# A change to a kernel

A Trainium2 kernel in raw Bass. Each change is traced through the code before it is run; then its result is given, and at the end why.

## The inputs

From the reference program:

~~~python
D_MODEL = 1024
BATCH = 1
SEQ = 512
DEPTH = 2
CTX_LEN = 256
GRID_W = 64
BLOCK = 128
WINDOW = 128
ROPE_BASE = 10000.0
EPS = 1e-6
N_MOD = 6
D_FF = 4 * D_MODEL
A_HEADS = 4
A_HEAD_DIM = D_MODEL // 8
A_WIDTH = A_HEADS * A_HEAD_DIM
A_GATES = 4 * A_HEADS
B_HEADS = 8
B_KV_HEADS = 2
B_HEAD_DIM = D_MODEL // 16
B_WIDTH = B_HEADS * B_HEAD_DIM
B_KV_WIDTH = B_KV_HEADS * B_HEAD_DIM
AB_IN = 4 * A_WIDTH + A_GATES + B_WIDTH + 2 * B_KV_WIDTH
AB_OUT = A_WIDTH + B_WIDTH
C_HEADS = 8
C_KV_HEADS = 2
C_HEAD_DIM = D_MODEL // 8
C_WIDTH = C_HEADS * C_HEAD_DIM
C_KV_WIDTH = C_KV_HEADS * C_HEAD_DIM
C_IN = C_WIDTH + 2 * C_KV_WIDTH
D_MIX = D_MODEL
HEAD_DIM = 64
A_WIDTH_2 = A_HEADS * HEAD_DIM
A_CHUNK = 128
B_DK = 64
B_DV = 64
B_WIDTH_2 = B_HEADS * B_DV
B_CONV = 4
B_CHUNK = 64
C_HEADS_2 = 4
C_DK = 32
C_DV = 64
C_KEY = C_HEADS_2 * C_DK
C_WIDTH_2 = C_HEADS_2 * C_DV
C_RANK = 16
C_TAU = 16.0
C_CHUNK = 64
D_FF_2 = 2816
ALPHA = (2.0 * DEPTH) ** 0.25
EPS_2 = 1e-5
def setup_inputs(seed=0):
    out = dict(first_inputs(seed))
    for name, value in second_inputs(seed + 1).items():
        if name != "x":
            out[name + "_2"] = value
    return out
def setup_inputs(seed=0):
    import zlib
    import numpy as np
    out = dict(_drawn_inputs(seed))
    spreads = {}
    factors = {'norm1_g': 3.129,
     'mlstm_norm_g': 8.0,
     'swa_q_norm_g': 8.0,
     'swa_k_norm_g': 8.0,
     'swa_sink': 8.0,
     'c_q_norm_g': 8.0,
     'c_k_norm_g': 8.0,
     'sgu_ln_g_2': 8.0,
     'sgu_ln_b_2': 57.543,
     'sgu_b_2': 3.502,
     'gdn_norm_g_2': 2.838,
     'gla_gate_b_2': 8.0,
     'gla_norm_g_2': 5.131}
    for name, (base, spread) in spreads.items():
        noise = np.random.default_rng([zlib.crc32(name.encode()), seed]).standard_normal(out[name].shape)
        drawn = base * np.exp(spread * noise) if base else spread * noise
        out[name] = __import__('jax').numpy.asarray(drawn.astype(out[name].dtype))
    for name, factor in factors.items():
        out[name] = (out[name] * factor).astype(out[name].dtype)
    return out
~~~

## The kernel

This version passes the check below. Parts that the changes do not touch are left out, as marked.

~~~python
from contextlib import ExitStack
import numpy as np
import concourse.bass as bass
from concourse import mybir
F32 = mybir.dt.float32
F32R = mybir.dt.float32r
ALU = mybir.AluOpType
ACT = mybir.ActivationFunctionType
AX = mybir.AxisListType.X
P = 128
D = 1024
KD = D // P
CTX = 256
SEQ = 512
TOK = CTX + SEQ
NT = TOK // P
NCT = CTX // P
NLT = SEQ // P
# ... lines 19 to 42 left out
SECOND = [("m_ge", 128), ("sel", 1024), ("selp", 512), ("m_gla", 128), ("bd_gla", 256),
# ... lines 44 to 46 left out
    for name, cols in names:
# ... lines 48 to 51 left out
FIRST_AT, N_FIRST = offsets(FIRST)
SECOND_AT, N_SECOND = offsets(SECOND)
# ... lines 54 to 86 left out
def ftiles(w, cols, kt=KD):
# ... lines 88 to 102 left out
def ttiles(w, cols, kt=KD):
# ... lines 104 to 132 left out
        self.sem = sem
# ... lines 134 to 138 left out
    def next(self, who, step=1):
        self.seen[who] = self.seen.get(who, 0) + step
        return self.seen[who]
# ... lines 142 to 147 left out
        self.first = 0
# ... lines 149 to 155 left out
def program(nc, xT_d, vec_d, shared_d, first_d, second_d, gup_d, sguw_d, sgub_d, crow_d, ada_d, w_d, out_d):
    with ExitStack() as ctx:
        def sb(name, cols):
            return ctx.enter_context(nc.sbuf_tensor(name, [P, cols], F32))
        def signal(name):
            return Signal(ctx.enter_context(nc.semaphore(name)))
# ... lines 162 to 165 left out
        XH = ctx.enter_context(nc.sbuf_tensor("XH", [P, 2 * KD, TOK], F32))
        X, H = XH[:, 0:KD, :], XH[:, KD:2 * KD, :]
# ... lines 168 to 174 left out
        con2 = sb("con2", max(N_FIRST, N_SECOND))
        mods = ctx.enter_context(nc.sbuf_tensor("mods", [P, 2, 2, 48], F32))
        amul = ctx.enter_context(nc.sbuf_tensor("amul", [P, 2, 2, 2, 8], F32))
        cs = ctx.enter_context(nc.sbuf_tensor("cs", [P, 8, 2], F32))
        small = sb("small", 160)
        PS = ctx.enter_context(nc.psum_tensor("PS", [P, 8, 512], F32))
        def V(name, i=0, n=1):
            return vec[:, VOFF[name][0] + i:VOFF[name][0] + i + n]
        def C(name, i=0, n=P):
            if name in SHARED_AT:
                return con[:, SHARED_AT[name] + i:SHARED_AT[name] + i + n]
            at = FIRST_AT[name] if name in FIRST_AT else SECOND_AT[name]
            return con2[:, at + i:at + i + n]
        def area(at, *dims, of=arena):
            n = int(np.prod(dims))
            assert at + n <= ARENA, (at, n)
            a = of[:, at:at + n]
            if len(dims) == 2:
                return a.rearrange("p (a b) -> p a b", a=dims[0])
            if len(dims) == 3:
                return a.rearrange("p (a b c) -> p a b c", a=dims[0], b=dims[1])
            return a
# ... lines 197 to 200 left out
        small_loaded = signal("sgu_loaded")
# ... lines 202 to 210 left out
        dve_step = signal("dve_step")
# ... lines 212 to 225 left out
        def a_link(act, ins):
            ins.then_inc(act_step.sem, 1)
            act.wait_ge(act_step.sem, act_step.next("act"))
        def v_link(dve, ins):
            ins.then_inc(dve_step.sem, 1)
            dve.wait_ge(dve_step.sem, dve_step.next("dve"))
# ... lines 232 to 502 left out
        def split_dve(src, second, segs):
            def fn(dve):
                for k in range(KD):
                    for lo, hi in segs:
                        split_input(dve, src, second, k, lo, hi)
                    split_ahead(dve, k, 3)
            return fn
        def copy_act(dst, scale=1.0):
# ... lines 511 to 523 left out
        scratch = sb("scratch", 512)
        diags = scratch
        rstd = sb("rstd", 512)
        mean = sb("mean", 512)
        ada_extra = sb("ada_extra", 512)
        silu_ctx = sb("silu_ctx", D)
# ... lines 530 to 606 left out
        def modulate(l, n):
            def affine(act, k, lo, hi):
                for s, a, b in streams(lo, hi):
                    ins = nc.scalar.activation(H[:, k, a:b], H[:, k, a:b], ACT.Identity,
                                               bias=mods[:, l, s, 24 * n + k:24 * n + k + 1], scale=amul[:, l, s, n, k:k + 1])
                return ins
            return affine
        def layer_norm_affine(name, l):
            def affine(act, k, lo, hi):
                return nc.scalar.activation(X[:, k, lo:hi], H[:, k, lo:hi], ACT.Identity, bias=V(name + "_b", 8 * l + k),
                                            scale=V(name + "_g", 8 * l + k))
# ... lines 618 to 665 left out
        def head_norm(items, at):
            sq = [area(at + 512 * i, 512) for i in range(HSQ)]
            rs = [area(at + 512 * (HSQ + i), 512) for i in range(HRS)]
            per = -(-len(items) // -(-len(items) // HRS))
            def width(it):
                return it[0].shape[-1]
            def act_fn(act):
                for g in range(0, len(items), per):
                    group = range(g, min(g + per, len(items)))
                    for i in group:
                        if i >= HSQ:
                            act.wait_ge(hn_sum.sem, hn_sum.at("act", i - HSQ))
                        nc.scalar.activation(sq[i % HSQ][:, 0:width(items[i])], items[i][0], ACT.Square).then_inc(hn_sq.sem, 1)
                    for i in group:
                        act.wait_ge(hn_sum.sem, hn_sum.at("act", i))
                        if i >= HRS:
                            act.wait_ge(hn_done.sem, hn_done.at("act", i - HRS))
                        it = items[i]
                        ins = nc.scalar.activation(rs[i % HRS][:, 0:width(it)], PS[:, i % 8, 0:width(it)], ACT.Ln, bias=V(it[4]), scale=it[3])
                    a_link(act, ins)
                    for i in group:
                        r = rs[i % HRS][:, 0:width(items[i])]
                        nc.scalar.activation(r, r, ACT.Exp, scale=-0.5).then_inc(hn_std.sem, 1)
                hn_sum.advance("act", len(items))
                hn_done.advance("act", len(items))
            def pe_fn(pe):
                for i, it in enumerate(items):
                    pe.wait_ge(hn_sq.sem, hn_sq.at("pe", i))
                    if i >= 8:
                        pe.wait_ge(hn_std.sem, hn_std.at("pe", i - 8))
                    pe.matmul(PS[:, i % 8, 0:width(it)], C(it[2]), sq[i % HSQ][:, 0:width(it)], start=True, stop=True).then_inc(hn_sum.sem, 1)
                hn_sq.advance("pe", len(items))
                hn_std.advance("pe", len(items))
            def dve_fn(dve):
                for i, (src, dst, _, _, _, gain, extra) in enumerate(items):
                    r = rs[i % HRS][:, 0:src.shape[-1]]
                    dve.wait_ge(hn_std.sem, hn_std.at("dve", i))
                    ins = nc.vector.scalar_tensor_tensor(out=dst, in0=src, scalar=gain, in1=r, op0=ALU.mult, op1=ALU.mult)
                    if extra is not None:
                        v_link(dve, ins)
                        ins = nc.vector.tensor_tensor(dst, dst, extra, ALU.mult)
                    ins.then_inc(hn_done.sem, 1)
                hn_std.advance("dve", len(items))
            return pe_fn, act_fn, dve_fn
# ... lines 710 to 731 left out
        def attention(groups, scale, p_at, pt_at, by_diagonal):
# ... lines 733 to 779 left out
                                ins = pe.transpose(turned_ps, p_tile, C("ident"))
# ... lines 781 to 810 left out
                            nc.vector.tensor_scalar(diag(u), C("ident"), col(u, 5), None, ALU.mult).then_inc(at_n.sem, 1)
# ... lines 812 to 817 left out
            def act_fn(act):
                for i in range(n + 4):
# ... lines 820 to 828 left out
                    if 2 <= i < n + 2:
# ... lines 830 to 837 left out
                        nc.scalar.activation(turned[gi % 2][:, 0:kt, j * P:j * P + P], src, ACT.Copy).then_inc(at_tc.sem, 1)
# ... lines 839 to 878 left out
        def split_hidden(h_hi, h, h_lo):
            def post(dve, o, lo, hi):
                dve.wait_ge(evac[o.who].sem, o.freed)
                v_link(dve, high_part(h_hi(lo, hi), h(lo, hi)))
                nc.vector.tensor_tensor(h_lo(lo, hi), h(lo, hi), h_hi(lo, hi).bitcast(F32), ALU.subtract).then_inc(hidden_ready.sem, 1)
# ... lines 884 to 929 left out
        def gates_act(act):
# ... lines 931 to 934 left out
            nc.scalar.activation(T1, T1, ACT.Ln, bias=V("one")[0:64]).then_inc(gate_act.sem, 1)
# ... lines 936 to 939 left out
        def gates_dve(dve):
# ... lines 941 to 951 left out
            nc.vector.tensor_tensor(g_, g_, F_, ALU.subtract).then_inc(gate_rows.sem, 1)
# ... lines 953 to 982 left out
        def mlstm_pe(pe):
# ... lines 984 to 1000 left out
            for n, (i, s) in enumerate(STEPS):
# ... lines 1002 to 1009 left out
                for d in range(2):
                    a, b, _ = reach(d, s, lo, hi)
                    for u in range(a // P, b // P):
                        first = 0 if d == 0 or lo else u
                        last = lo // P + u if d == 0 else hi // P - 1
# ... lines 1015 to 1017 left out
        def mlstm_act(act):
# ... lines 1019 to 1023 left out
            for n, (i, s) in enumerate(STEPS):
# ... lines 1025 to 1029 left out
                for d in range(2):
                    a, b, q = reach(d, s, lo, hi)
                    bias = gt[:, s, d, h:h + 1]
# ... lines 1033 to 1084 left out
        def mlstm_out_act(act):
            rs = small[:, 136:160]
            a_link(act, nc.scalar.activation(rs, rs, ACT.Ln, bias=V("eps1"), scale=1.0 / P))
            nc.scalar.activation(rs, rs, ACT.Exp, scale=-0.5).then_inc(mo_std.sem, 1)
# ... lines 1089 to 1094 left out
        def mlstm_out_dve(dve):
# ... lines 1096 to 1101 left out
            for h in range(4):
                rows = qa[:, h, :].rearrange("p (t c) -> p t c", c=P)
                nc.vector.tensor_tensor(rows, rows, row_sq[:, h, :].unsqueeze(2).to_broadcast([P, NT, P]), ALU.mult).then_inc(mo_ht.sem, 1)
# ... lines 1105 to 1168 left out
        up_, vp_ = area(0, 2, 512), area(1024, 2, 512)
        qkv = area(2048, 12, 512)
        zp = area(8192, 4, 512)
        de, be = area(10240, 512), area(10752, 512)
        qg, kg = area(11264, 512), area(11776, 512)
        rg = area(12288, 2, 512)
        gl = area(13312, 512)
        vg = area(13824, 4, 256)
        ktok, vtok = area(14848, 4, 512), area(16896, 4, 512)
        SC = 14848
        XL = X[:, :, CTX:TOK]
        Y = H[:, :, CTX:TOK]
# ... lines 1181 to 1220 left out
        def conv_act(t):
            def late(act):
                act.wait_ge(cv.sem, cv.next("act"))
                nc.scalar.activation(qkv[:, t, :], area(SC + 2048 + 512 * (t % 4), 512), ACT.Silu).then_inc(cv_done.sem, 1)
            return late
        def in_plan(l):
            dsts = [up_[:, 0, :], up_[:, 1, :], vp_[:, 0, :], vp_[:, 1, :]] + [qkv[:, m, :] for m in range(12)] \
                + [zp[:, m, :] for m in range(4)] + [be, de, qg, kg, rg[:, 0, :], rg[:, 1, :], gl]
            t = []
            for i, d in enumerate(dsts):
                if i < 4:
                    t.append(ftile(x_x, LAT, "act", func_act(to_lat(d), ACT.Gelu_apprx_tanh)))
                elif i < 16:
                    t.append(ftile(x_x, LAT, "act", copy_act(to_lat(d)), post=conv_dve(l, i - 4), late=conv_act(i - 4)))
                elif i < 20 or i in (24, 25):
                    t.append(ftile(x_x, LAT, "act", func_act(to_lat(d), ACT.Silu)))
                else:
                    t.append(ftile(x_x, LAT, "dve", copy_dve(to_lat(d))))
            t.append(ttile(x_x, range(NCT, NT), 2, "act", copy_act(lambda lo, hi: vg[:, lo // P - NCT, :])))
            return together(t, 4)
        def mix_plan():
# ... lines 1242 to 1246 left out
            banks.first = 2
            tiles = with_sums([ftile(x_x, LAT, "dve", ev_for(m)) for m in range(KD)], "mean")
            banks.first = 0
# ... lines 1250 to 1272 stand in the diff
            pe.wait_ge(sg_sq.sem, sg_sq.next("pe"))
            for t in range(2):
                ins = pe.matmul(PS[:, 1, :], C("ones"), sq2[:, t, :], start=(t == 0), stop=(t == 1))
            ins.then_inc(sg_t.sem, 1)
            pe.wait_ge(sg_v.sem, sg_v.next("pe"))
            for n in range(NLT):
                for t in range(2):
# ... lines 1280 to 1391 stand in the diff
        kbeta = area(19968, 4, 512)
        (gr_exp, gr_rows, gr_r4, gr_t, gr_tc, gr_kv) = (signal(n) for n in (
            "gdn_gate_exps", "gdn_row_args", "gdn_rows", "gdn_rows_turned", "gdn_rows_token_major", "gdn_kv_turned"))
        def rows_act(act, l):
# ... lines 1396 to 1401 left out
            nc.scalar.activation(small[0:8, 56:57], V("a_log", l)[0:8], ACT.Exp).then_inc(gr_exp.sem, 1)
# ... lines 1403 to 1405 left out
            nc.scalar.activation(R4[64:72, :], s1, ACT.Exp).then_inc(gr_r4.sem, 1)
            act.wait_ge(gr_t.sem, gr_t.next("act"))
            nc.scalar.activation(R4T, PS[:, 0, :].rearrange("p (a b) -> p a b", a=4), ACT.Copy).then_inc(gr_tc.sem, 1)
        def rows_dve(dve, l):
            r = de[0:8]
            s0, s1 = rstd[0:8, :], mean[0:8, :]
            v_link(dve, nc.vector.memset(R4, 0.0))
            dve.wait_ge(gr_exp.sem, gr_exp.next("dve"))
            v_link(dve, nc.vector.scalar_tensor_tensor(out=s0, in0=r, scalar=0.0, in1=s0, op0=ALU.max, op1=ALU.add))
            v_link(dve, nc.vector.tensor_scalar(s0, s0, small[0:8, 56:57], -1.0, ALU.mult, ALU.mult))
            v_link(dve, nc.vector.tensor_tensor_scan(r, C("rs128", 0, 512)[0:8], s0, 0.0, ALU.mult, ALU.add))
            r3 = r.rearrange("p (c t) -> p c t", t=P)
            nc.vector.tensor_tensor(s1.rearrange("p (c t) -> p c t", t=P), r3[:, :, P - 1:P].to_broadcast([8, 4, P]), r3,
                                    ALU.subtract).then_inc(gr_rows.sem, 1)
# ... lines 1420 to 1449 left out
            def chunk(self, n):
                return self.all[:, n // 2, P * (n % 2):P * (n % 2) + P]
# ... lines 1452 to 1458 stand in the diff
            return XH[rows, 2 * h + n // 2, P * (n % 2) + cols.start:P * (n % 2) + cols.stop]
        def lt_blocks(q):
            return XH[quad(q), :, 0:CTX].rearrange("p k (a t) -> p t k a", a=2)[:, 32 * q:32 * q + 32, :, :]
        def lt_cols(rows, heads, cols):
            return XH[rows, 2 * heads.start:2 * heads.stop, 0:CTX].rearrange("p k (a t) -> p k a t", a=2)[:, :, :, cols]
        def half(h):
            return slice(64 * (h % 2), 64 * (h % 2) + 64)
# ... lines 1466 to 1480 stand in the diff
                pe.matmul(PS[:, 0, :], C("selp", P * p)[0:8], R4[0:8, :], start=True, stop=True).then_inc(so_beta.sem, 1)
                for s in range(2):
# ... lines 1483 to 1493 left out
                        ins = pe.matmul(PS[:, 2 + 4 * s, P * n:P * n + P], qkv[half(s), 4 + p, P * n:P * n + P],
                                        kbeta[half(s), p, P * n:P * n + P], start=True, stop=True)
# ... lines 1496 to 1501 stand in the diff
                    h, n, i = 4 * g + m // 4, m % 4, 16 * g + m
                    pe.matmul(PS[quad(1), g, 32 * m:32 * m + 32], lt(h, n, quad(0), quad(1)), X64[quad(0), i, 0:32], start=True, stop=True)
                    ins = pe.matmul(PS[quad(3), 2 + g, 32 * m:32 * m + 32], lt(h, n, quad(2), quad(3)), X64[quad(2), i, 0:32],
# ... lines 1505 to 1520 left out
            for r in range(4):
# ... lines 1522 to 1524 left out
                for m in range(8):
                    ins = pe.matmul(PS[TOP, r, 64 * m:64 * m + 64], lt(2 * r + m // 4, m % 4, LOW, TOP), X64[LOW, 8 * r + m, :],
                                    start=True, stop=True)
                ins.then_inc(so_z.sem, 1)
# ... lines 1529 to 1538 stand in the diff
                    nc.scalar.activation(Y32[quad(q), 16 * g:16 * g + 16, :], PS[quad(q), q - 1 + g, :].rearrange("p (m c) -> p m c", m=16),
                                         ACT.Copy).then_inc(so_yc.sem, 1)
            for g in range(2):
                act.wait_ge(so_off.sem, so_off.next("act"))
                nc.scalar.activation(X64[quad(1), 16 * g:16 * g + 16, 0:32], PS[quad(1), 4 + g, :].rearrange("p (m c) -> p m c", m=16),
                                     ACT.Copy, scale=-1.0).then_inc(so_offa.sem, 1)
            for r in range(4):
                act.wait_ge(so_z.sem, so_z.next("act"))
                if r >= 2:
                    act.wait_ge(so_top.sem, so_top.at("act", r - 2))
# ... lines 1549 to 1558 stand in the diff
                dve.wait_ge(so_in.sem, so_in.next("dve"))
# ... lines 1560 to 1566 left out
                for s in range(2):
                    A, products = pt_of(2 * p + s).all, [PS[:, i + 4 * s, :].rearrange("p (a b) -> p a b", a=2) for i in (2, 3)]
                    dve.wait_ge(so_exp.sem, so_exp.next("dve"))
# ... lines 1570 to 1589 stand in the diff
                for q in (0, 2):
                    nc.vector.tensor_scalar(lt_cols(quad(q), slice(4 * g, 4 * g + 4), slice(32 * q + 32, 32 * q + 64)),
                                            PS[quad(q), 4 + q + g, :].rearrange("p (k a c) -> p k a c", k=8, a=2), -1.0, None,
                                            ALU.mult).then_inc(so_offv.sem, 1)
            for r in range(4):
                dve.wait_ge(so_top.sem, so_top.next("dve"))
                nc.vector.tensor_scalar(lt_cols(LOW, slice(2 * r, 2 * r + 2), TOP), PS[LOW, 4 + r, :].rearrange("p (k a c) -> p k a c", k=4, a=2),
# ... lines 1597 to 1604 stand in the diff
            "rec_exp_rows", "rec_exp_spread", "rec_qk_decayed", "rec_total_spread", "rec_total_exp", "rec_k_product", "rec_rest", "rec_solved",
            "rec_u", "rec_update", "rec_state", "rec_outputs"))
        def rec_pe(pe):
# ... lines 1608 to 1614 left out
            for p in range(4):
                if p >= 2:
                    pe.wait_ge(re_qd.sem, re_qd.next("pe"))
                pe.matmul(PS[:, 1 + p % 2, :], C("selp", P * p)[0:8], egx[0:8, :], start=True, stop=True).then_inc(re_eg.sem, 1)
            pe.wait_ge(re_gtx.sem, re_gtx.at("pe", 0))
            for n in range(4):
                cols = slice(P * n, P * n + P)
# ... lines 1622 to 1637 left out
                for h in range(8):
                    ins = pe.matmul(PS[half(h), 4 + h // 2, cols], uu[:, 64 * h:64 * h + 64], pt_of(h).chunk(n), start=(n == 0), stop=True,
                                    skip_group_check=True)
# ... lines 1641 to 1644 left out
        def rec_act(act):
            nc.scalar.activation(egx[0:8, :], de[0:8, :], ACT.Exp).then_inc(re_eg0.sem, 1)
            act.wait_ge(re_gt.sem, re_gt.next("act"))
            nc.scalar.activation(gtot, PS[:, 0, 0:16].rearrange("p (q n) -> p q n", q=4), ACT.Exp).then_inc(re_gtx.sem, 1)
            for n in range(4):
# ... lines 1650 to 1652 left out
                nc.scalar.activation(uu, PS[:, 3 if n == 0 else 2, :], ACT.Copy).then_inc(re_u.sem, 1)
            re_o.advance("act", 4)
        def rec_dve(dve):
# ... lines 1656 to 1660 left out
            for n in range(4):
                if n >= 1:
                    dve.wait_ge(re_w.sem, re_w.next("dve"))
                    nc.vector.tensor_tensor(rr, vtok[:, n, :], PS[:, 0, :], ALU.subtract).then_inc(re_r.sem, 1)
                if n < 3:
# ... lines 1666 to 1670 left out
                    else:
                        nc.vector.tensor_tensor(S, S, gtot[:, :, n:n + 1].to_broadcast([P, 4, P]), ALU.mult)
                        v_link(dve, nc.vector.tensor_tensor(tS, update, blocks_of, ALU.mult))
                        nc.vector.tensor_tensor(S, S, tS, ALU.add).then_inc(re_sn.sem, 1)
# ... lines 1675 to 1681 stand in the diff
        def second_loads(l):
            def fn(act):
# ... lines 1684 to 1689 stand in the diff
        stages = []
        def add(pe=None, act=None, dve=None, barrier=True):
            stages.append((pe, act, dve, barrier))
        def add_gemm(tiles, before=None):
            tiles[0]["input_ready"] = (xlo_ready, Fresh.need)
            def act_fn(e):
                if before:
                    before(e)
                gemm_evac(e, "act", tiles)
            add(lambda e: gemm_pe(e, tiles), act_fn, lambda e: gemm_evac(e, "dve", tiles), barrier="sums" not in tiles[-1])
        class Norms:
            affine = 0
        def add_norm(segs, eps, centred, affine, summed=True, before=None, last=False):
# ... lines 1703 to 1707 left out
            add(None if summed else lambda e: norm_pe(e, segs),
                lambda e: norm_act(e, segs, eps, centred, affine, summed), dve_fn, barrier=last)
# ... lines 1710 to 1728 left out
        add_gemm(c_plan(), before=rope_act)
# ... lines 1730 to 1735 left out
        add_gemm(mlp_plans(1, LAT))
        add_split(X, True, LAT)
# ... lines 1738 to 1752 stand in the diff
            add_gemm(ffn_plans(l))
            add_norm(LAT, "eps2", True, layer_norm_affine("ln3", l), last=(l == 1))
# ... lines 1755 to 1777 left out
        def _(pool):
            for n in Splits.order:
                slot = n % RING
                pool.wait_ge(hi_ready.sem, n - RAW_SLABS + 1)
                nc.gpsimd.tensor_tensor(ring_lo[:, slot, :, :], ring[:, slot, :, :], ring_hi[:, slot, :, :].bitcast(F32),
                                        ALU.subtract).then_inc(lo_ready.sem, 1)
        @block.sync
        def _(sp):
# ... lines 1786 to 1791 left out
            for k in range(KD):
                sp.wait_ge(affine_done.sem, Norms.affine - KD + k + 1)
                sp.dma_start(out_d[P * k:P * k + P, :], X[:, k, CTX:TOK]).then_inc(stored.sem, 16)
            sp.wait_ge(stage.sem, 3 * sum(barrier for _, _, _, barrier in stages))
            sp.wait_ge(stored.sem, 16 * KD)
def kernel(**inputs):
# ... lines 1798 to 1808 left out
    packed = dict(
# ... lines 1810 to 1817 left out
        gdn_g=np.tile(a["gdn_norm_g_2"], (1, 2)).T, gla_gb=columns(a["gla_gate_b_2"]), gla_g=np.tile(a["gla_norm_g_2"], (1, 2)).T,
# ... lines 1819 to 1840 left out
    shared, first, second = consts()
    arrays = dict(
        xT=np.concatenate([a["ctx"][0], a["x"][0]], 0).T, vec=vec, shared=shared, first=first, second=second,
        gup=a["gla_gate_up_2"], sguw=a["sgu_w_2"].transpose(0, 3, 1, 2), sgub=a["sgu_b_2"].reshape(2, 512), crow=crow, ada_later=ada_later,
        weights=w_all)
    nc = bacc.Bacc("TRN2", target_bir_lowering=False, num_devices=1)
    ins, args = {}, []
# ... lines 1848 to 1855 left out
~~~

## The check

Each version is built for the chip and then run in the instruction-level simulator with its race detector on. The run must end, and the outputs must be finite and agree with the reference within bounds. A version can fail by a data race, a semaphore race, a deadlock, NaN or inf, wrong values, a read of memory that it has not written, or a refusal by the build. The simulator fills memory that was never written with NaN and refuses most reads of bytes that still belong to an earlier tile. The race detector takes semaphore waits and drains, with what follows from them, as order. Queue order serves between TensorE's matmuls and transposes, except in the row-tile case below; on another engine it does not order a compute instruction's write after an earlier compute instruction's read, whatever the distance. It also counts as data races, when nothing orders them, two engines on one PSUM bank and 32-partition quadrant, reads included; two matmuls from different row tiles of one tiling mode into one bank and quadrant; and two Pool instructions in which different Q7 cores both read or both write the same 16 partitions, the cores being counted from each operand's start partition. A wait on an engine's compute instruction covers its earlier compute instructions. Most reads of SBUF or PSUM bytes last written under another tensor's name are refused, padding included.

## Change 1, to the kernel above

~~~diff
--- before.py
+++ after.py
@@ -1250,23 +1250,27 @@
             return together(tiles, 4)
         sg_mean, sg_sq, sg_std, sg_v, sg_t, sg_tc, sg_z, sg_w = (signal(n) for n in (
             "sgu_centred", "sgu_squares", "sgu_std", "sgu_v_normed", "sgu_v_turned", "sgu_v_token_major", "sgu_mixed", "sgu_w_masked"))
-        wsT = area(SC, 4, P)
-        bs_row = area(SC + 512, 512)
-        gup = area(SC + 1024, P)
-        vt = area(SC + 1536, 4, 256)
-        sq2 = area(SC + 2560, 2, 512)
-        def sgu_act(act):
-            act.wait_ge(sg_mean.sem, sg_mean.next("act"))
-            for t in range(2):
-                ins = nc.scalar.activation(sq2[:, t, :], vp_[:, t, :], ACT.Square)
-            ins.then_inc(sg_sq.sem, 1)
-            act.wait_ge(sg_t.sem, sg_t.next("act"))
-            a_link(act, nc.scalar.activation(rstd[:], PS[:, 1, :], ACT.Ln, bias=V("eps2"), scale=1.0 / 256))
-            nc.scalar.activation(rstd[:], rstd[:], ACT.Exp, scale=-0.5).then_inc(sg_std.sem, 1)
-            act.wait_ge(sg_t.sem, sg_t.next("act"))
-            nc.scalar.activation(vt[:, 0:2, :], PS[:, 2, :].rearrange("p (a b) -> p a b", a=2), ACT.Copy)
-            nc.scalar.activation(vt[:, 2:4, :], PS[:, 3, :].rearrange("p (a b) -> p a b", a=2), ACT.Copy).then_inc(sg_tc.sem, 1)
-        def sgu_pe(pe):
+        wsT = con2[:, N_SECOND:N_SECOND + 4 * P].rearrange("p (a b) -> p a b", a=4)
+        bs_row = scratch
+        gup = ada_extra[:, 0:P]
+        sq2 = Y[:, 6:8, :]
+        def vt(n, cols):
+            return Y[:, 6 + n // 2, 256 * (n % 2) + cols.start:256 * (n % 2) + cols.stop]
+        bc, e1, e2, kdec = (area(4096 + 512 * i, 512) for i in range(4))
+        pTg = area(4096, 4, 512)
+        Sg = area(6144, 8, 256)
+        kdt = area(10752, 4, P)
+        gtg = small[:, 48:56]
+        (ga_low, ga_arg, ga_log, ga_cum, ga_exp, ga_prod, ga_kt, ga_ktc, ga_s, ga_pt, ga_st, ga_state, ga_o) = (signal(n) for n in (
+            "gla_gate_product", "gla_gate_arg", "gla_gate_log", "gla_decay_sums", "gla_decays", "gla_decayed_qk", "gla_k_turned",
+            "gla_k_token_major", "gla_scores", "gla_scores_masked", "gla_updates", "gla_states", "gla_outputs"))
+        GS = (4, 5, 2, 3)
+        UPDATE_BANKS = ((6, 7), (2, 3))
+        def update_bank(c):
+            return PS[:, UPDATE_BANKS[c % 2][c // 4], 256 * (c // 2 % 2):256 * (c // 2 % 2) + 256]
+        def units_pe(pe, l):
+            pe.wait_ge(small_loaded.sem, 64 + 48 * l)
+            pe.matmul(PS[:, 4, :], gup[0:16, :], gl[0:16, :], start=True, stop=True).then_inc(ga_low.sem, 1)
             for t in range(2):
                 ins = pe.matmul(PS[:, 0, :], C("ones"), vp_[:, t, :], start=(t == 0), stop=(t == 1))
             ins.then_inc(sg_z.sem, 1)
@@ -1280,112 +1284,122 @@
                     ins = pe.transpose(PS[:, 2 + n // 2, 256 * (n % 2) + P * t:256 * (n % 2) + P * t + P],
                                        vp_[:, t, P * n:P * n + P], C("ident"))
             ins.then_inc(sg_t.sem, 1)
+            pe.wait_ge(ga_prod.sem, ga_prod.next("pe"))
+            for n in range(NLT):
+                ins = pe.transpose(PS[:, 5, P * n:P * n + P], kdec[:, P * n:P * n + P], C("ident"))
+            ins.then_inc(ga_kt.sem, 1)
             pe.wait_ge(sg_tc.sem, sg_tc.next("pe"))
+            pe.wait_ge(ga_ktc.sem, ga_ktc.next("pe"))
+            for c in range(7):
+                o, n = 64 * (c % 2), c // 2
+                ins = pe.matmul(update_bank(c), kdt[o:o + 64, n, :], vg[o:o + 64, n, :], start=True, stop=True)
+            ins.then_inc(ga_st.sem, 1)
             pe.wait_ge(sg_w.sem, sg_w.next("pe"))
             for h in range(4):
                 o = 64 * (h % 2)
                 for n in range(NLT):
-                    dst = PS[o:o + 64, 4 + h // 2, P * n:P * n + P]
-                    pe.matmul(dst, vt[:, n, 64 * h:64 * h + 64], wsT[:, h, :], start=True, stop=False)
+                    dst = PS[o:o + 64, h // 2, P * n:P * n + P]
+                    pe.matmul(dst, vt(n, slice(64 * h, 64 * h + 64)), wsT[:, h, :], start=True, stop=False)
                     ins = pe.matmul(dst, C("ones")[0:1, 0:64], bs_row[0:1, P * h:P * h + P], start=False, stop=True)
             ins.then_inc(sg_z.sem, 1)
-        def sgu_dve(dve, l):
-            dve.wait_ge(small_loaded.sem, 64 + 48 * l)
-            nc.vector.tensor_tensor(wsT, wsT, C("m_ge").unsqueeze(1).to_broadcast([P, 4, P]), ALU.mult).then_inc(sg_w.sem, 1)
+            pe.wait_ge(ga_state.sem, ga_state.next("pe"))
+            for h in range(4):
+                for n in range(NLT):
+                    a, b = 32 * h, P * n
+                    ins = pe.matmul(PS[:, GS[h], b:b + P], kg[a:a + 32, b:b + P], qg[a:a + 32, b:b + P], start=True, stop=True)
+                ins.then_inc(ga_s.sem, 1)
+            pe.wait_ge(ga_pt.sem, ga_pt.next("pe", 4))
+            for n in range(NLT):
+                for p in range(2):
+                    for j in range(2):
+                        h = 2 * p + j
+                        ins = pe.matmul(PS[64 * j:64 * j + 64, 6 + p, P * n:P * n + P], vg[:, n, 64 * h:64 * h + 64],
+                                        pTg[:, n, P * h:P * h + P], start=True, stop=False, skip_group_check=True)
+                    for c in (2 * n, 2 * n + 1):
+                        if c >= 1:
+                            ins = pe.matmul(PS[:, 6 + p, 64 * c:64 * c + 64], Sg[:, c, P * p:P * p + P], qg[:, 64 * c:64 * c + 64],
+                                            start=False, stop=True, skip_group_check=True)
+            ins.then_inc(ga_o.sem, 1)
+        def units_act(act, l):
+            act.wait_ge(ga_low.sem, ga_low.next("act"))
+            a_link(act, nc.scalar.activation(bc, PS[:, 4, :], ACT.Identity, bias=V("gla_gb", l)))
+            a_link(act, nc.scalar.activation(e1, bc, ACT.Abs))
+            a_link(act, nc.scalar.activation(e1, e1, ACT.Exp, scale=-1.0))
+            nc.scalar.activation(e1, e1, ACT.Ln, bias=V("one")).then_inc(ga_log.sem, 1)
+            act.wait_ge(sg_mean.sem, sg_mean.next("act"))
+            for t in range(2):
+                ins = nc.scalar.activation(sq2[:, t, :], vp_[:, t, :], ACT.Square)
+            ins.then_inc(sg_sq.sem, 1)
+            act.wait_ge(sg_t.sem, sg_t.next("act"))
+            a_link(act, nc.scalar.activation(rstd[:], PS[:, 1, :], ACT.Ln, bias=V("eps2"), scale=1.0 / 256))
+            nc.scalar.activation(rstd[:], rstd[:], ACT.Exp, scale=-0.5).then_inc(sg_std.sem, 1)
+            act.wait_ge(ga_cum.sem, ga_cum.next("act"))
+            nc.scalar.activation(e1, bc, ACT.Exp)
+            nc.scalar.activation(gtg, bc.rearrange("p (c t) -> p c t", t=64)[:, :, 63], ACT.Exp)
+            nc.scalar.activation(e2, bc, ACT.Exp, scale=-1.0)
+            nc.scalar.activation(kdec, kdec, ACT.Exp).then_inc(ga_exp.sem, 1)
+            act.wait_ge(sg_t.sem, sg_t.next("act"))
+            nc.scalar.activation(Y[:, 6, :], PS[:, 2, :], ACT.Copy)
+            nc.scalar.activation(Y[:, 7, :], PS[:, 3, :], ACT.Copy).then_inc(sg_tc.sem, 1)
+            act.wait_ge(ga_kt.sem, ga_kt.next("act"))
+            nc.scalar.activation(kdt, PS[:, 5, :].rearrange("p (a b) -> p a b", a=4), ACT.Copy).then_inc(ga_ktc.sem, 1)
+        def centre_v_dve(dve):
             dve.wait_ge(sg_z.sem, sg_z.next("dve"))
             v_link(dve, nc.vector.tensor_scalar(mean[:], PS[:, 0, :], 1.0 / 256, None, ALU.mult))
             for t in range(2):
                 ins = nc.vector.tensor_tensor(vp_[:, t, :], vp_[:, t, :], mean[:], ALU.subtract)
             ins.then_inc(sg_mean.sem, 1)
+        def mask_w_dve(dve, l):
+            dve.wait_ge(small_loaded.sem, 64 + 48 * l)
+            nc.vector.tensor_tensor(wsT, wsT, C("m_ge").unsqueeze(1).to_broadcast([P, 4, P]), ALU.mult).then_inc(sg_w.sem, 1)
+        def norm_v_dve(dve, l):
             dve.wait_ge(sg_mean.sem, sg_mean.next("dve"))
             dve.wait_ge(sg_std.sem, sg_std.next("dve"))
             for t in range(2):
                 v_link(dve, nc.vector.tensor_tensor(vp_[:, t, :], vp_[:, t, :], rstd[:], ALU.mult))
                 ins = nc.vector.tensor_scalar(vp_[:, t, :], vp_[:, t, :], V("sgu_g", 2 * l + t), V("sgu_b", 2 * l + t), ALU.mult, ALU.add)
             ins.then_inc(sg_v.sem, 1)
+        def sgu_out_dve(dve):
             dve.wait_ge(sg_z.sem, sg_z.next("dve"))
             for t in range(2):
-                nc.vector.tensor_tensor(Y[:, t, :], up_[:, t, :], PS[:, 4 + t, :], ALU.mult)
-        bc, qd_, kx, kdec = (area(SC + 2048 + 512 * i, 512) for i in range(4))
-        kdt = area(SC + 4096, 4, P)
-        pTg = area(SC + 4608, 4, 512)
-        Sg = area(SC + 6656, 9, 256)
-        blocks = area(0, 256)
-        gtg = small[:, 48:56]
-        (ga_low, ga_arg, ga_log, ga_cum, ga_exp, ga_prod, ga_kt, ga_ktc, ga_s, ga_pt, ga_st, ga_state, ga_o) = (signal(n) for n in (
-            "gla_gate_product", "gla_gate_arg", "gla_gate_log", "gla_decay_sums", "gla_decays", "gla_decayed_qk", "gla_k_turned",
-            "gla_k_token_major", "gla_scores", "gla_scores_masked", "gla_updates", "gla_states", "gla_outputs"))
-        GS = (0, 1, 6, 7)
-        def update_bank(c):
-            return PS[:, 2 + 2 * (c % 2) + c // 4, 256 * (c // 2 % 2):256 * (c // 2 % 2) + 256]
-        def gla_act(act, l):
-            act.wait_ge(ga_low.sem, ga_low.next("act"))
-            a_link(act, nc.scalar.activation(bc, PS[:, 0, :], ACT.Identity, bias=V("gla_gb", l)))
-            a_link(act, nc.scalar.activation(qd_, bc, ACT.Abs))
-            a_link(act, nc.scalar.activation(qd_, qd_, ACT.Exp, scale=-1.0))
-            nc.scalar.activation(qd_, qd_, ACT.Ln, bias=V("one")).then_inc(ga_log.sem, 1)
-            act.wait_ge(ga_cum.sem, ga_cum.next("act"))
-            nc.scalar.activation(qd_, bc, ACT.Exp)
-            nc.scalar.activation(gtg, bc.rearrange("p (c t) -> p c t", t=64)[:, :, 63], ACT.Exp)
-            nc.scalar.activation(kx, bc, ACT.Exp, scale=-1.0)
-            nc.scalar.activation(kdec, kdec, ACT.Exp).then_inc(ga_exp.sem, 1)
-            act.wait_ge(ga_kt.sem, ga_kt.next("act"))
-            nc.scalar.activation(kdt, PS[:, 1, :].rearrange("p (a b) -> p a b", a=4), ACT.Copy).then_inc(ga_ktc.sem, 1)
-        def gla_dve(dve, l):
+                nc.vector.tensor_tensor(Y[:, t, :], up_[:, t, :], PS[:, t, :], ALU.mult)
+        def gla_decay_dve(dve):
             dve.wait_ge(ga_log.sem, ga_log.next("dve"))
-            v_link(dve, nc.vector.scalar_tensor_tensor(out=bc, in0=bc, scalar=0.0, in1=qd_, op0=ALU.min, op1=ALU.subtract))
-            v_link(dve, nc.vector.tensor_scalar(kx, bc, 1.0 / 16.0, None, ALU.mult))
-            v_link(dve, nc.vector.tensor_tensor_scan(bc, C("rs64", 0, 512), kx, 0.0, ALU.mult, ALU.add))
+            v_link(dve, nc.vector.scalar_tensor_tensor(out=bc, in0=bc, scalar=0.0, in1=e1, op0=ALU.min, op1=ALU.subtract))
+            v_link(dve, nc.vector.tensor_scalar(e2, bc, 1.0 / 16.0, None, ALU.mult))
+            v_link(dve, nc.vector.tensor_tensor_scan(bc, C("rs64", 0, 512), e2, 0.0, ALU.mult, ALU.add))
             b3 = bc.rearrange("p (c t) -> p c t", t=64)
             nc.vector.tensor_tensor(kdec.rearrange("p (c t) -> p c t", t=64), b3[:, :, 63:64].to_broadcast([P, 8, 64]), b3,
                                     ALU.subtract).then_inc(ga_cum.sem, 1)
+        def gla_products_dve(dve):
             dve.wait_ge(ga_exp.sem, ga_exp.next("dve"))
-            nc.vector.scalar_tensor_tensor(out=qd_, in0=qg, scalar=32 ** -0.5, in1=qd_, op0=ALU.mult, op1=ALU.mult)
-            nc.vector.tensor_tensor(kx, kx, kg, ALU.mult)
             nc.vector.tensor_tensor(kdec, kdec, kg, ALU.mult).then_inc(ga_prod.sem, 1)
-            v_link(dve, nc.vector.memset(Sg[:, 0, :], 0.0))
+            nc.vector.scalar_tensor_tensor(out=qg, in0=qg, scalar=32 ** -0.5, in1=e1, op0=ALU.mult, op1=ALU.mult)
+            nc.vector.tensor_tensor(kg, kg, e2, ALU.mult)
+        def gla_states_dve(dve):
             dve.wait_ge(ga_st.sem, ga_st.next("dve"))
-            for c in range(7):
-                nc.vector.tensor_scalar(Sg[:, c + 1, :], Sg[:, c, :], gtg[:, c:c + 1], None, ALU.mult)
-                v_link(dve, nc.vector.tensor_tensor(blocks, update_bank(c), C("bd_gla", 0, 256), ALU.mult))
-                v_link(dve, nc.vector.tensor_tensor(Sg[:, c + 1, :], Sg[:, c + 1, :], blocks, ALU.add))
+            for odd in range(2):
+                for b in range(2):
+                    cs_ = [c for c in range(odd, 7, 2) if c // 4 == b]
+                    ins = nc.vector.tensor_tensor(Sg[:, cs_[0] + 1:cs_[-1] + 2:2, :],
+                                                  PS[:, UPDATE_BANKS[odd][b], 0:256 * len(cs_)].rearrange("p (a b) -> p a b", a=len(cs_)),
+                                                  C("bd_gla", 0, 256).unsqueeze(1).to_broadcast([P, len(cs_), 256]), ALU.mult)
+            v_link(dve, ins)
+            for c in range(1, 7):
+                ins = nc.vector.scalar_tensor_tensor(out=Sg[:, c + 1, :], in0=Sg[:, c, :], scalar=gtg[:, c:c + 1], in1=Sg[:, c + 1, :],
+                                                     op0=ALU.mult, op1=ALU.add)
+                if c < 6:
+                    v_link(dve, ins)
+            ins.then_inc(ga_state.sem, 1)
+        def gla_mask_dve(dve):
             for h in range(4):
                 dve.wait_ge(ga_s.sem, ga_s.next("dve"))
                 nc.vector.tensor_tensor(pTg[:, :, P * h:P * h + P], PS[:, GS[h], :].rearrange("p (n t) -> p n t", n=4),
                                         C("m_gla").unsqueeze(1).to_broadcast([P, 4, P]), ALU.mult).then_inc(ga_pt.sem, 1)
+        def gla_out_dve(dve):
             dve.wait_ge(ga_o.sem, ga_o.next("dve"))
             for p in range(2):
                 nc.vector.tensor_copy(Y[:, 6 + p, :], PS[:, 6 + p, :])
-        def gla_pe(pe, l):
-            pe.wait_ge(small_loaded.sem, 64 + 48 * l)
-            pe.matmul(PS[:, 0, :], gup[0:16, :], gl[0:16, :], start=True, stop=True).then_inc(ga_low.sem, 1)
-            pe.wait_ge(ga_prod.sem, ga_prod.next("pe"))
-            for n in range(NLT):
-                ins = pe.transpose(PS[:, 1, P * n:P * n + P], kdec[:, P * n:P * n + P], C("ident"))
-            ins.then_inc(ga_kt.sem, 1)
-            pe.wait_ge(ga_ktc.sem, ga_ktc.next("pe"))
-            for c in range(7):
-                o, n = 64 * (c % 2), c // 2
-                ins = pe.matmul(update_bank(c), kdt[o:o + 64, n, :], vg[o:o + 64, n, :], start=True, stop=True)
-            ins.then_inc(ga_st.sem, 1)
-            for h in range(4):
-                for n in range(NLT):
-                    a, b = 32 * h, P * n
-                    ins = pe.matmul(PS[:, GS[h], b:b + P], kx[a:a + 32, b:b + P], qd_[a:a + 32, b:b + P], start=True, stop=True)
-                ins.then_inc(ga_s.sem, 1)
-            pe.wait_ge(ga_pt.sem, ga_pt.next("pe", 4))
-            for n in range(NLT):
-                for p in range(2):
-                    for j in range(2):
-                        h = 2 * p + j
-                        pe.matmul(PS[64 * j:64 * j + 64, 6 + p, P * n:P * n + P], vg[:, n, 64 * h:64 * h + 64],
-                                  pTg[:, n, P * h:P * h + P], start=True, stop=False, skip_group_check=True)
-                    for c in (2 * n, 2 * n + 1):
-                        ins = pe.matmul(PS[:, 6 + p, 64 * c:64 * c + 64], Sg[:, c, P * p:P * p + P], qd_[:, 64 * c:64 * c + 64],
-                                        start=False, stop=True, skip_group_check=True)
-            ins.then_inc(ga_o.sem, 1)
-        gla_norm = [head_norm([(Y[:, 6 + p, :], Y[:, 6 + p, :], "blk64", 1.0 / 64, "eps2", V("gla_g", l), rg[:, p, :]) for p in range(2)], SC)
-                    for l in range(2)]
         l2_qk = head_norm([(qkv[:, t, :], qkv[:, t, :], "blk64", 1.0, "epsl", 0.125 if t < 4 else 1.0, None) for t in range(8)], SC)
         R4 = area(18944, 512)
         R4T = area(19456, 4, P)
@@ -1452,7 +1466,7 @@
         def pair(view512):
             return Block4(view512.rearrange("p (a b) -> p a b", a=2))
         def pt_of(h):
-            return pair(area(512 * h, 512)) if h < 4 else pair(H[:, h - 2, CTX:TOK])
+            return pair(area(22016 + 512 * h, 512)) if h < 4 else pair(H[:, h - 2, CTX:TOK])
         def lt_of(h):
             return XH[:, 2 * h:2 * h + 2, 0:CTX]
         def lt(h, n, rows, cols):
@@ -1466,15 +1480,15 @@
         def quad(q):
             return slice(32 * q, 32 * q + 32)
         LOW, TOP, FULL = slice(0, 64), slice(64, 128), slice(0, 128)
-        X64 = area(10752, 32, 64)
-        LD, XD = area(12800, 32, 32), area(13824, 32, 32)
-        Y32, Y64 = area(12800, 32, 32), area(13824, 16, 64)
+        X64 = area(4096, 32, 64)
+        LD, XD = area(18944, 32, 32), silu_ctx[:].rearrange("p (a b) -> p a b", a=32)
+        Y32, Y64 = area(6144, 32, 32), area(7168, 16, 64)
         outer = area(24064, 256)
         (so_beta, so_kb, so_kk, so_in, so_arg, so_exp, so_L, so_x, so_y, so_yc, so_off, so_offa, so_offv, so_z, so_zc, so_top, so_topc) = (signal(n) for n in (
             "solve_beta_spread", "solve_beta_keys", "solve_key_products", "solve_inputs", "solve_decay_args", "solve_decays", "solve_L",
             "solve_inverses32", "solve_y32", "solve_y32_copied", "solve_off32", "solve_off32_by_act", "solve_off32_by_dve", "solve_y64",
             "solve_y64_copied", "solve_off64", "solve_off64_copied"))
-        def solve_pe(pe):
+        def form_pe(pe):
             for p in range(4):
                 if p >= 1:
                     pe.wait_ge(so_kb.sem, so_kb.at("pe", p - 1))
@@ -1496,6 +1510,7 @@
                 ins.then_inc(so_kk.sem, 1)
             so_kb.advance("pe", 4)
             so_L.advance("pe", 8)
+        def solve_pe(pe):
             pe.wait_ge(so_x.sem, so_x.next("pe"))
             for g in range(2):
                 for m in range(16):
@@ -1529,10 +1544,11 @@
                 if r >= 1:
                     corner(r - 1)
             corner(3)
-        def solve_act(act):
+        def form_act(act):
             for h in range(8):
                 act.wait_ge(so_arg.sem, so_arg.next("act"))
                 nc.scalar.activation(pt_of(h).all, pt_of(h).all, ACT.Exp).then_inc(so_exp.sem, 1)
+        def solve_act(act):
             for g in range(2):
                 act.wait_ge(so_y.sem, so_y.next("act"))
                 for q in (1, 3):
@@ -1549,10 +1565,9 @@
                 nc.scalar.activation(Y64[TOP, 8 * (r % 2):8 * (r % 2) + 8, :], PS[TOP, r, :].rearrange("p (m c) -> p m c", m=8),
                                      ACT.Copy).then_inc(so_zc.sem, 1)
             so_top.advance("act", 4)
-        def solve_dve(dve):
-            nc.vector.memset(X64[quad(0), :, 32:64], 0.0)
+        def form_dve(dve):
             v_link(dve, nc.vector.memset(XD, 0.0))
-            nc.vector.memset(area(13824, 1024)[:, 0:1024:33], 1.0)
+            nc.vector.memset(silu_ctx[:, 0:1024:33], 1.0)
             for p in range(4):
                 dve.wait_ge(so_beta.sem, so_beta.next("dve"))
                 nc.vector.tensor_tensor(kbeta[:, p, :], qkv[:, 4 + p, :], PS[:, 0, :], ALU.mult).then_inc(so_kb.sem, 1)
@@ -1570,20 +1585,38 @@
                     v_link(dve, nc.vector.tensor_tensor(lt_of(2 * p + s), A, products[0], ALU.mult))
                     nc.vector.tensor_tensor(A, A, products[1], ALU.mult).then_inc(so_L.sem, 1)
             so_kk.advance("dve", 4)
-            for q in range(4):
-                ins = nc.vector.transpose(LD[quad(q), :, :], lt_blocks(q))
-            v_link(dve, ins)
-            for j in range(31):
+        def rows_dve_of_inverse(dve, first, last):
+            for j in range(first, last):
                 below, cols = 31 - j, j + 1
                 o = outer[:, 0:below * cols].rearrange("p (i c) -> p i c", i=below)
                 v_link(dve, nc.vector.tensor_tensor(o, LD[:, j + 1:32, j].unsqueeze(2).to_broadcast([P, below, cols]),
                                                     XD[:, j, 0:cols].unsqueeze(1).to_broadcast([P, below, cols]), ALU.mult))
                 v_link(dve, nc.vector.tensor_tensor(XD[:, j + 1:32, 0:cols], XD[:, j + 1:32, 0:cols], o, ALU.subtract))
+        def solve_dve(dve, l):
+            def blocks_in(q):
+                return nc.vector.transpose(LD[quad(q), :, :], lt_blocks(q))
+            blocks_in(0)
+            blocks_in(1)
+            centre_v_dve(dve)
+            blocks_in(2)
+            gla_decay_dve(dve)
+            v_link(dve, blocks_in(3))
+            mask_w_dve(dve, l)
+            norm_v_dve(dve, l)
+            gla_products_dve(dve)
+            rows_dve_of_inverse(dve, 0, 10)
+            gla_states_dve(dve)
+            rows_dve_of_inverse(dve, 10, 24)
+            sgu_out_dve(dve)
+            gla_mask_dve(dve)
+            rows_dve_of_inverse(dve, 24, 31)
             for q in range(4):
-                if q < 3:
-                    nc.vector.transpose(X64[quad(q), :, 32 * (q % 2):32 * (q % 2) + 32].rearrange("p m c -> p c m"),
-                                        XD[quad(q), :, :].rearrange("p i c -> p c i"))
-                ins = nc.vector.transpose(lt_blocks(q), XD[quad(q), :, :])
+                nc.vector.transpose(lt_blocks(q), XD[quad(q), :, :])
+            gla_out_dve(dve)
+            nc.vector.memset(X64[quad(0), :, 32:64], 0.0)
+            for q in range(3):
+                ins = nc.vector.transpose(X64[quad(q), :, 32 * (q % 2):32 * (q % 2) + 32].rearrange("p m c -> p c m"),
+                                          XD[quad(q), :, :].rearrange("p i c -> p c i"))
             ins.then_inc(so_x.sem, 1)
             for g in range(2):
                 dve.wait_ge(so_off.sem, so_off.next("dve"))
@@ -1597,8 +1630,8 @@
                                         -1.0, None, ALU.mult).then_inc(so_topc.sem, 1)
         S = area(11264, 4, P)
         uu = area(11776, 512)
-        tS = area(12288, 4, P)
-        egx = area(12800, 512)
+        tS = area(13824, 4, P)
+        egx = area(14336, 512)
         gtot = small[:, 64:80].rearrange("p (q n) -> p q n", q=4)
         rr = area(13312, 512)
         (re_eg0, re_eg, re_qd, re_gt, re_gtx, re_w, re_r, re_t, re_u, re_s, re_sn, re_o) = (signal(n) for n in (
@@ -1675,7 +1708,8 @@
             dve.wait_ge(re_o.sem, re_o.next("dve", 4))
             for p in range(4):
                 nc.vector.tensor_copy(Y[:, 2 + p, :], PS[:, 4 + p, :])
-        gdn_norm = [head_norm([(Y[:, 2 + p, :], Y[:, 2 + p, :], "blk64", 1.0 / 64, "eps2", V("gdn_g", l), zp[:, p, :]) for p in range(4)], SC)
+        mix_norm = [head_norm([(Y[:, 2 + p, :], Y[:, 2 + p, :], "blk64", 1.0 / 64, "eps2", V("gdn_g", l), zp[:, p, :]) for p in range(4)]
+                              + [(Y[:, 6 + p, :], Y[:, 6 + p, :], "blk64", 1.0 / 64, "eps2", V("gla_g", l), rg[:, p, :]) for p in range(2)], SC)
                     for l in range(2)]
         def rope_act(act):
             act.dma_start(con2[:, FIRST_AT["cos128"]:N_FIRST], first_d[:, FIRST_AT["cos128"]:N_FIRST]).then_inc(rope_loaded.sem, 16)
@@ -1684,6 +1718,9 @@
                 if l == 0:
                     act.dma_start(con2[:, 0:N_SECOND], second_d).then_inc(small_loaded.sem, 16)
                 act.dma_start(wsT, sguw_d[l]).then_inc(small_loaded.sem, 16)
+            return fn
+        def third_loads(l):
+            def fn(act):
                 act.dma_start(bs_row[0:1, :], sgub_d[l:l + 1]).then_inc(small_loaded.sem, 16)
                 act.dma_start(gup[0:16, :], gup_d[l]).then_inc(small_loaded.sem, 16)
             return fn
@@ -1738,15 +1775,13 @@
         for l in range(2):
             add_gemm(ffn_plans(l), before=second_loads(l))
             add_norm(LAT, "eps2", True, layer_norm_affine("ln1", l))
-            add_gemm(in_plan(l))
-            add(sgu_pe, sgu_act, lambda e, l=l: sgu_dve(e, l))
-            add(lambda e, l=l: gla_pe(e, l), lambda e, l=l: gla_act(e, l), lambda e, l=l: gla_dve(e, l))
-            add(*gla_norm[l])
+            add_gemm(in_plan(l), before=third_loads(l))
             add(*l2_qk)
             add(lambda e, l=l: rows_pe(e, l), lambda e, l=l: rows_act(e, l), lambda e, l=l: rows_dve(e, l))
-            add(solve_pe, solve_act, solve_dve)
+            add(form_pe, form_act, form_dve)
+            add(lambda e, l=l: (units_pe(e, l), solve_pe(e)), lambda e, l=l: (units_act(e, l), solve_act(e)), lambda e, l=l: solve_dve(e, l))
             add(rec_pe, rec_act, rec_dve)
-            add(*gdn_norm[l])
+            add(*mix_norm[l])
             add_split(H, True, LAT)
             add_gemm(mix_plan())
             add_norm(LAT, "eps2", True, layer_norm_affine("ln2", l))
~~~

### Trace

1. The hunks in order.
 - SGU/GLA names: `wsT` moves to `con2[:, N_SECOND:N_SECOND+512]`, `bs_row` to `scratch`, `gup` to `ada_extra`, and `sq2`/`vt` to `Y[:, 6:8]`. `bc,e1,e2,kdec` and `pTg` take arena 4096..6144, `Sg` 6144..8192, `kdt` 10752..11264. The banks are GS (4,5,2,3) and updates (6,7),(2,3).
 - The SGU and GLA functions merge into `units_pe`, `units_act` and DVE pieces.
 - `pt_of` for h<4 goes to 22016..24064, `X64` to 4096, `LD` to 18944, `XD` to `silu_ctx`, `Y32` to 6144, `Y64` to 7168.
 - The solve functions split into form and solve, and the DVE pieces interleave.
 - `tS` goes to 13824 and `egx` to 14336. The two output norms merge.
 - The loads split into `second_loads` (con2, wsT) and `third_loads` (bs_row, gup).
 - Stage order becomes in_plan, l2_qk, rows, form, units+solve, rec, mix_norm.

2. Arena lifetimes. `qkv` is 2048..8192: q 2048..4096, k 4096..6144, v 6144..8192. The new units buffers cover k and v only. `form_pe` reads k (`qkv[half(s), 4 + p, ...]`) and ends in a barrier stage. `ktok`, `vtok` (14848..18944) lie apart from the new buffers. `kbeta` ends at 22016 where `pt_of(0)` starts, and `pt_of(3)` ends at 24064 where `outer` starts. `kdt` covers `be`, whose printed consumers come before units. `tS` and `egx` cover `vg`, finished by rec, and `rg` (12288..13312) survives for the merged norm. Closed on the printed lines.

3. `LD` covers R4 and R4T (18944..19968). `form_pe` reads R4 before the barrier. Whether rec reads R4T lies in omitted lines, so nothing is concluded.

4. Does `pTg` overwrite live `e1`/`e2`? The products read them on DVE with no link of their own, but `rows_dve_of_inverse(dve, 0, 10)` follows with v_links, and a wait covers earlier instructions. kdec's PE read precedes `ga_s`, which the mask waits on. PE reads the new qg and kg only after `ga_state`, incremented by a later DVE instruction than their writes. Closed.

5. `Sg` indices. Even c: b=0 gives c=0,2, slots 1,3 (`1:4:2`); b=1 gives 4,6, slots 5,7 (`5:8:2`). Odd: 1,3 gives 2,4; 5 gives `6:7:2`, slot 6. The recurrence runs c=1..6 and writes slots 2..7, linked each time. Slot 0 is never read, since PE tests `c >= 1`. Sizes agree with 8 slots.

6. PSUM in units. Low product: bank 4. Sums: 0 and 1. Turned v: 2 and 3. Turned k: 5. Updates for even c use rows 0..63 into banks 6,7, and odd c use rows 64..127 into 2,3, so no two row tiles share a bank. ACT's reads of 2,3 finish before `sg_tc` and of 5 before `ga_ktc`. Each scores head has its own bank, and 2,3 are reused after `ga_state`. Outputs in 6,7 wait for `ga_pt`, after DVE read the updates. SGU output in 0,1 follows DVE's read of 0 (through `sg_mean`, then `sg_sq`) and ACT's read of 1 (through `sg_std`, then `sg_v`). Within banks 6,7, the first `start=True` per column group at n=0 is followed by later starts at other columns. The Trainium skill's PSUM page says a start clears the bank's bits over the quadrants. n=1 starts after n=0's sums are complete, and each n's Sg matmuls follow that n's starts. For p, j=0 and j=1 are different quadrants. Values hold.

7. Could the merged stage deadlock? PE gives `ga_low` and `sg_z`; DVE transposes, then centres and gives `sg_mean`; ACT has given `ga_log` and gives `sg_sq`; PE gives `sg_t`; ACT gives `sg_std`. DVE has taken `ga_log` and given `ga_cum`, and masks wsT. `norm_v` gives `sg_v`; PE turns v; ACT has given `ga_exp`; DVE gives `ga_prod`; PE gives `ga_kt`; ACT gives `sg_tc` and `ga_ktc`; PE gives `ga_st`. DVE gives `ga_state` after its first ten rows, and PE gives `sg_z` without it. The last links, `ga_s`, `ga_pt`, `ga_o` and then `so_x`, are in order. No cycle.

8. X64, Y32 and Y64 reuse `pTg` and `Sg`. The X64 writes come after `gla_out_dve` waits for `ga_o`, so PE has read both. ACT writes Y32 after `so_y`, which follows `so_x`. XD is written in form and read in the next stage. Closed.

9. Load counts. Layer 0: con2 16, wsT 16, bs_row 16, gup 16, total 64. Layer 1 adds 48. Waits of `64 + 48 * l` match, and no intermediate value is waited on. `third_loads` writes `scratch` right after a norm stage without a barrier; whether that norm uses scratch is in omitted lines.

10. Who waits for con2 before its first use? `second_loads(0)` issues `act.dma_start(con2[:, 0:N_SECOND], second_d)`. In the earlier order the SGU DVE function waited on `small_loaded`, and `gla_pe` did so too, before rows and solve; the stage barriers carried that onward. Both waits are now inside units: `units_pe` and `mask_w_dve`. The stages ahead of units are l2_qk, rows and form.

11. `form_pe` begins with `pe.matmul(PS[:, 0, :], C("selp", P * p)[0:8], R4[0:8, :], ...)`. The printed list `SECOND = [("m_ge", 128), ("sel", 1024), ("selp", 512), ...` puts selp into that DMA's target: `C` returns a con2 slice at `SECOND_AT`. For p=0 there is no wait at all in front of the matmul, and for p>=1 only `so_kb`. `so_kb` comes from DVE after `so_beta`, so it brings no DMA completion.

12. Does something else order the DMA before that read? A stage barrier counts engine arrivals (`3 * sum(...)`). ACT's arrival covers its instructions but not a DMA it issued: the DMA page of the Trainium skill says the ordering available is the completion semaphore at its full count. `second_loads` and `third_loads` do not wait. `rows_dve` as printed waits only on `gr_exp`, then reads `C("rs128", 0, 512)`, in con2 if rs128 belongs to SECOND. Parts of rows_pe and rows_act are omitted; the preceding program gave them no need of such a wait, since an earlier stage had it. On the printed lines the con2 write and the selp read in layer 0 have no ordering. In practice the transfer finishes during the ffn stage, so values would probably be right, but the detector judges by order.

13. Whether con2 is wide enough for wsT depends on N_FIRST, whose lines are omitted, so that remains open.

14. Weighing: the lost wait on `small_loaded` ahead of the first con2 readers is the one fault that follows from printed lines. It does not depend on timing and is met in layer 0, before units. The R4T overlay, the scratch load and the con2 width stay unproved. The forecast is a data race between the con2 load and a read in rows or form, most plainly the selp matmul.

Verdict before the run: it fails with a data race (chance of passing: 17 in 100).

### Result

The version failed with a data race.

~~~text
RaceCondition: Single-core race (core 0)
READ(con2) without proper synchronization with prior op WRITE(con2) that updates sgu_loaded to 16, but this READ only waited on sgu_loaded >= 0. The prior op is SDMA packets on HWDGE queue of Activation (qActDynamicHW) engines 0,1,2,3,4,5,6,7,8,9,10,11,12,13,14,15 (#166 on engine 0).
Prior Instruction I-21115 : ACT DMACopy wait:S[stage_done]>=42 out=[dt.float32@con2_set:[[3584, 128], [1, 3072]]] in=[dt.float32@second_dram_set:[[3072, 128], [1, 3072]]] queue=qActDynamicHW mode=Copy oob_is_err=True cce_op=AluOpType.bypass single_packet=False ant_dge_precooked=True  update:S[sgu_loaded]+=16
Current Instruction I-26118 : DVE TensorScalarPtr wait:S[dve_step]>=613 out=[dt.float32@arena_set+10240:[[24608, 8], [1, 512]]] in=[dt.float32@con2_set+2048:[[3584, 8], [1, 512]], 0, dt.float32@rstd_set:[[512, 8], [1, 512]]] op0=AluOpType.mult reverse0=False op1=AluOpType.add reverse1=False apply_transpose=False is_tensor_scalar_addr=False is_scalar_tensor_tensor=True is_tensor_tensor_scan=True negate_second_output=False  update:S[dve_step]++1
~~~

## Trying a fix

Steps 10 to 12 found it: I-21115 is the con2 load, I-26118 the `rs128` scan in `rows_dve`, with `sgu_loaded` unwaited. A PE wait in the l2_qk stage serves all later stages through its barrier. Separately, `gla_products_dve` overwrites `kg` unlinked after reading it; a link mends that.

~~~diff
--- before.py
+++ after.py
@@ -1375,5 +1375,5 @@
             dve.wait_ge(ga_exp.sem, ga_exp.next("dve"))
             nc.vector.tensor_tensor(kdec, kdec, kg, ALU.mult).then_inc(ga_prod.sem, 1)
-            nc.vector.scalar_tensor_tensor(out=qg, in0=qg, scalar=32 ** -0.5, in1=e1, op0=ALU.mult, op1=ALU.mult)
+            v_link(dve, nc.vector.scalar_tensor_tensor(out=qg, in0=qg, scalar=32 ** -0.5, in1=e1, op0=ALU.mult, op1=ALU.mult))
             nc.vector.tensor_tensor(kg, kg, e2, ALU.mult)
         def gla_states_dve(dve):
@@ -1777,5 +1777,5 @@
             add_norm(LAT, "eps2", True, layer_norm_affine("ln1", l))
             add_gemm(in_plan(l), before=third_loads(l))
-            add(*l2_qk)
+            add(lambda e, l=l: (e.wait_ge(small_loaded.sem, 64 + 48 * l), l2_qk[0](e)), l2_qk[1], l2_qk[2])
             add(lambda e, l=l: rows_pe(e, l), lambda e, l=l: rows_act(e, l), lambda e, l=l: rows_dve(e, l))
             add(form_pe, form_act, form_dve)
~~~

All four loads are issued before l2_qk, so 64, and 112 in layer 1, can be reached without deadlock, and the full count covers con2. The barrier then orders rows and form. The link on the `qg` product also covers the earlier `kdec` product's read of `kg`. The message's row of 3584 columns holds 3072 plus 512 for `wsT`. What remains is a hidden fault in the later overlays, such as a left-out reader of `R4T`. Chance of passing: 77 in 100.

The patched version passed the check.

The pass confirms the `small_loaded` wait: it cures the fault, though the patched version was not run on a chip. PE now waits in l2_qk for all loads; a DVE or ACT wait in that stage would also serve. "All four loads" fits layer 0; layer 1 issues three. The `kg` link was not tested alone.

## Why change 1 failed

The deciding rule is in the skill's DMA page: only the full completion count orders data after a DMA. A stage barrier carries on a wait already made and makes none for a transfer. Before the change, `sgu_dve` and `gla_pe` made that wait ahead of rows and solve, and the barriers passed it on.

On a chip the order is equally missing, and a late transfer would give stale constants. A whole gemm stage and more lie between, so harm is possible but improbable; not run.

The trace in hindsight. The forecast was right. Steps 10 to 12 decided it. The closing step called the `selp` matmul the plainest case; the checker met the `rs128` scan first, as stage order gives. `Sg` slots 1 to 7 hold on a recount. Step 13's doubt closes by the message: con2 is 3584 wide and the load 3072, leaving exactly 512 for `wsT`. The patched version keeps the `R4T` overlay of step 3 and the `scratch` load of step 9, and the check passed with both. Step 4 did not look at the write of `kg` after the `kdec` product's read; no run reported it. Steps 2, 3, 9 and 13 leaned on left-out lines.

To carry over. When stages are reordered or a DMA wait moves with its function, list every reader of the loaded buffer and confirm that each is still ordered after the load's completion, as by a full-count wait on its semaphore, made on its own engine or passed on to it, since a stage barrier like this kernel's alone covers no transfer.
